# Two transformer layers: modulated norms, attention with pooling, gated convolutional feed-forward

A Trainium2 kernel in raw Bass, and a series of changes to it. Each change is traced through the code, then its result is given.

The kernel carries 640 tokens of 1024 features through two layers, each a list of 128-column weight units that TensorE multiplies with split operands (`whi`, `wlo` against `hh`, `hl`). SP streams raw weights in, ScalarE makes the high parts and VectorE the low parts, and these two engines empty the PSUM banks `bankA` and `bankB`, while GpSimd handles pooling and staging. At the start, `mod_blocks` computes the modulation from `wmod` while `x` is loaded, squared and reduced for norm 0. A norm passes from `square` to `stat`, `deviation`, `reciprocal`, `spread` and `scale_row`. The engines are ordered by hand-counted semaphores, some of which start with a credit that TensorE adds with `pe.sem_inc`.

## The inputs

The reference program's inputs, by name, type and shape:

~~~text
x_prompt: float32 [1, 128, 1024]
x_sample: float32 [1, 512, 1024]
cache_b_k: float32 [1, 1, 128, 4, 64]
cache_b_v: float32 [1, 1, 128, 4, 64]
cache_c_k: float32 [1, 1, 128, 2, 64]
cache_c_v: float32 [1, 1, 128, 2, 64]
cache_d_k: float32 [1, 1, 128, 8, 64]
cache_d_v: float32 [1, 1, 128, 8, 64]
c: float32 [1, 1024]
c_ctx: float32 [1024]
w_mod: float32 [2, 1024, 6144]
b_mod: float32 [2, 6144]
g_mix_pre: float32 [2, 1024]
g_mix_post: float32 [2, 1024]
g_ffn_pre: float32 [2, 1024]
g_ffn_post: float32 [2, 1024]
w_in_even: float32 [1, 1024, 1536]
w_pool: float32 [1, 4, 64, 64]
pool_scale: float32 [1, 256]
g_q_b: float32 [1, 64]
g_k_b: float32 [1, 64]
w_in_odd: float32 [1, 1024, 2304]
sink_c: float32 [1, 8]
rpb_d: float32 [1, 8, 15, 31]
w_mix_out: float32 [2, 1024, 1024]
w_ffn_in: float32 [2, 1024, 5632]
w_ffn_conv: float32 [2, 3, 5632]
w_ffn_out: float32 [2, 2816, 1024]
~~~

## The kernel

This version passes the check below. Parts that the changes do not touch are left out, as marked.

~~~python
from contextlib import ExitStack
import concourse.bass as bass
from concourse import mybir
from concourse.alu_op_type import AluOpType as ALU
F32 = mybir.dt.float32
F32R = mybir.dt.float32r
ACT = mybir.ActivationFunctionType
AX = mybir.AxisListType
P = 128
D = 1024
KD = D // P
NS = 512
NP = 128
NT = NS + NP
HT = NT // 2
DH = 64
SCALE = DH ** -0.5
BIG = 3e38
EPS = 1e-6
FH = 11
PAD = 8
AW = PAD + NS + 2 * PAD + NP + PAD
AP0 = PAD + NS + 2 * PAD
UW = 1 + NS + 2 + NP + 1
UP0 = 1 + NS + 2
CW = UW - 2
CP0 = UP0 - 1
SLOT = FH * P
CTX0, PR0 = NS, NS + NP
POOL_STEPS = 18
RPB = 15 * 64
UNITS = {}
NU = 0
for _l, _in in ((0, 12), (1, 18)):
    for _kind, _count in (("in", _in), ("mix", 8), ("fin0", 22), ("fout0", 8), ("fin1", 22), ("fout1", 8)):
        UNITS[(_l, _kind)] = (NU, _count)
        NU += _count
PHASES = list(UNITS)
JOBS = 10
PAIRS = ([("B", it, i) for it in range(3) for i in range(2)],
         [(kind, it, i) for kind in "CD" for it in range(2) for i in range(2)])
class Job:
    def __init__(self, kind, it, pair, t, half, index, latent, staged):
        self.kind, self.it, self.pair, self.t, self.half = kind, it, pair, t, half
        self.index = index
# ... lines 46 to 74 left out
UNITS_OF = attention_units()
def kchunks(phase):
    return FH if phase[1].startswith("fout") else KD
def program(nc, a, o):
    with ExitStack() as ctx:
        place = [16512]
        def at(name, shape, dt, byte):
            return nc.alloc_sbuf_tensor_at(name, shape, dt, offset=byte)
        def sb(name, shape, dt=F32):
            n = 4
            for s in shape[1:]:
                n *= s
            t = at(name, shape, dt, place[0])
            place[0] += (n + 31) // 32 * 32
            return t
        def sem(name):
            return ctx.enter_context(nc.semaphore(name))
# ... lines 92 to 133 left out
        def over(name, shape, dt=F32):
            n = 4
            for s in shape[1:]:
                n *= s
            t = at(name, shape, dt, pos[0])
            pos[0] += n
            return t
# ... lines 141 to 161 left out
        yf = y[:, :, :].rearrange("p k n -> p (k n)")
        def ring(base, n, width, where=work):
            return [where[:, base + i * width:base + (i + 1) * width] for i in range(n)]
        sq = ring(0, 2, NT)
        tn = ring(1280, 2, NT)
        hf = ring(2560, 2, NT)
        ub = ring(0, 2, UW)
        cb = ring(2 * UW, 2, CW)
        sg = work[:, 2 * UW + 2 * CW:2 * UW + 3 * CW]
        fft = work[:, 2 * UW + 3 * CW:2 * UW + 3 * CW + NT]
        mraw = [work[:, i * 1024:(i + 1) * 1024] for i in range(4)]
        apad = ring(0, 2, AW)
        ptmp = ring(2 * AW, 2, AW)
# ... lines 175 to 184 left out
        ps = ctx.enter_context(nc.psum_tensor("ps", [P, 8, 512], F32))
# ... lines 186 to 200 left out
        s_fa = sem("first_half_read")
        s_fb = sem("second_half_read")
        s_const = sem("constants_loaded")
        s_ctx = sem("cached_context_loaded")
        s_ctx1 = sem("cached_context_1_loaded")
        s_cvec = sem("c_loaded")
        s_xk = [sem(f"x_loaded_{k}") for k in range(KD)]
        s_azero = sem("pool_pads_zeroed")
        s_uzero = sem("conv_pads_zeroed")
        s_csilu = sem("c_activated")
        s_cwide = sem("wide_c_loaded")
        s_cwsilu = sem("wide_c_activated")
        s_mch = [sem("mod_chunk_loaded_0"), sem("mod_chunk_loaded_1")]
# ... lines 214 to 278 left out
        def slot(t, s, k):
            return t[:, s, k * P:(k + 1) * P]
        CONSTS = [("cos", cos[:, :]), ("sin", sin[:, :]), ("maskd", maskd[:, :]),
# ... lines 282 to 286 left out
        def chunk(t, k):
            return t[:, bass.ds(k, 1), :].rearrange("p a n -> p (a n)")
        def part(t, k, f, n):
            return t[:, bass.ds(k, 1), f:f + n].rearrange("p a n -> p (a n)")
        turned_probs = [ps[:, 4, :], ps[:, 7, :]]
        values_bank = ps[:, 6, :]
        def scores_of(job, c0, c1):
            return psf[:, 1024 * job.half + c0:1024 * job.half + c1]
        def mod_col(layer, part, stream):
            c = 48 * layer + 8 * part
            return mod[:, stream, c:c + KD]
        SEG = ((0, 0, NS), (1, NS, NT))
        def norm_index(layer, which):
            return 4 * layer + which
        @block.sync
        def _(sp):
            w8, w11 = a["w8"], a["w11"]
            def load(src, s, width):
                return sp.dma_start(raw[:, s, 0:width], src.rearrange("a p n -> (a p) n")).then_inc(s_raw[s], 16)
            sp.dma_start(cvec[:, :], a["cvec"]).then_inc(s_cvec, 16)
            for s in range(4):
                sp.dma_start(mraw[s], a["wmod"][s]).then_inc(s_mraw[s], 16)
            for m in range(4, 16):
                sp.wait_ge(s_mlo, m - 3)
                sp.dma_start(mraw[m % 4], a["wmod"][m]).then_inc(s_mraw[m % 4], 16)
                if m < 12:
                    k = m - 4
                    sp.dma_start(x[:, k, :], a["x"][:, k * NT:(k + 1) * NT]).then_inc(s_xk[k], 16)
                if m >= 14:
                    load(w8[m - 14:m - 13], m - 14, KD * P)
            sp.dma_start(cwide0[:, :, :].rearrange("p a n -> p (a n)"), a["cwide"]).then_inc(s_cwide, 16)
            def wide(n, s, src, idx, kk):
                sp.wait_ge(s_lo, n - 1)
                load(src[bass.ds(idx, 1)], s, kk * P)
            def chunk_in(m, b, ring):
                sp.dma_start(ring[b], a["wmodt"][bass.ds(m, 1)].rearrange("a p n -> (a p) n")).then_inc(s_mch[b], 16)
            for b in range(2):
                chunk_in(b, b, ring0)
# ... lines 325 to 406 left out
            for k in range(KD):
                sp.wait_ge(s_tu, 56 + k + 3)
                sp.dma_start(o["x"][:, k * NT:(k + 1) * NT], x[:, k, :]).then_inc(s_outx, 16)
            sp.wait_ge(s_out, 16 * 4)
            sp.wait_ge(s_outx, 16 * KD)
        @block.scalar
        def _(act):
            def hi(s, kk, pair):
                act.wait_ge(s_raw[s], 16 * pair + 16)
                act.wait_ge(s_unit, 2 * pair + (s + 1))
                nc.scalar.activation(whi[:, s, 0:kk * P], raw[:, s, 0:kk * P], ACT.Copy).then_inc(s_hi, 1)
            def pairs(phase, evac):
                u0, n = UNITS[phase]
                nxt = PHASES.index(phase) + 1
                kk = kchunks(phase)
                knext = kchunks(PHASES[nxt]) if nxt < len(PHASES) else None
                def body(h, k2):
                    for s in range(2):
                        act.wait_ge(s_unit, 2 * h + (u0 + s + 3))
                        if k2 is not None:
                            hi(s, k2, h + (u0 // 2 + 1))
                        evac(h, s, 2 * h + (u0 + s))
                return body, n // 2, kk, knext
            def run(phase, evac):
                body, n, kk, knext = pairs(phase, evac)
                if knext == kk:
                    with act.Fori(0, n) as h:
                        body(h, kk)
                else:
                    with act.Fori(0, n - 1) as h:
                        body(h, kk)
                    body(n - 1, knext)
            def copy_a(dst, s, scale=1.0):
                nc.scalar.activation(dst, bankA[s], ACT.Copy, scale=scale).then_inc(s_fa, 1)
            def square(k, n, src, s):
                act.wait_ge(s_stat, k + (8 * n + 1))
                act.nop(nofuse=True)
                nc.scalar.activation(sq[s], src, ACT.Square).then_inc(s_sq, 1)
            def deviation(n):
                act.wait_ge(s_stat, 8 * n + 10)
                if n:
                    act.wait_ge(s_row, n)
                nc.scalar.activation(std[:, 0:5], token_sums[:, :, 0], ACT.Sqrt, bias=EPS).then_inc(s_std, 1)
            def load_sqrt():
                nc.scalar.activation(std[:, 5:6], ident[:, 0:1], ACT.Sqrt, bias=EPS)
            def pre_norm(layer, which, begun=False):
                n = norm_index(layer, which)
                part = 0 if which == 0 else 3
                hidx = 8 * (2 * layer + which // 2)
                if not begun:
                    deviation(n)
                with act.Fori(0, KD // 2) as h:
                    for s in range(2):
                        act.wait_ge(s_t, 2 * h + (8 * n + s + 1))
                        act.wait_ge(s_hl, 2 * h + (hidx + s + 1))
                        for st, f, t in SEG:
                            last = nc.scalar.activation(
                                hf[s][:, f:t], tn[s][:, f:t], ACT.Identity,
                                scale=coef[:, layer, st, which, bass.ds(2 * h + s, 1)],
                                bias=mod_col(layer, part, st)[:, bass.ds(2 * h + s, 1)])
                        last.then_inc(s_tu, 1)
                        act.wait_ge(s_tu, 2 * h + (8 * n + s + 3))
                        nc.scalar.activation(chunk(hh, 2 * h + s), hf[s], ACT.Copy).then_inc(s_hh, 1)
            def post_norm(layer, which, squares):
                n = norm_index(layer, which)
                if layer == 0:
                    act.wait_ge(s_mused, 26 if which == 1 else 80)
                deviation(n)
                if squares:
                    with act.Fori(0, 4) as h:
                        for s in range(2):
                            act.wait_ge(s_tu, 2 * h + (8 * n + s + 3))
                            square(2 * h + s, n + 1, chunk(x, 2 * h + s), s)
            act.wait_ge(s_cvec, 16)
# ... lines 481 to 484 left out
            for m in range(16):
                act.wait_ge(s_mraw[m % 4], 16 * (m // 4) + 16)
                act.wait_ge(s_mod, m + 1)
                nc.scalar.activation(mh[:, m % 2, :], mraw[m % 4], ACT.Copy).then_inc(s_mhi, 1)
                if m == 4:
                    act.wait_ge(s_const, 16 * n_const)
                    load_sqrt()
                k = m - 6
                if 0 <= k < KD:
                    act.wait_ge(s_xk[k], 16)
                    act.wait_ge(s_stat, k + 1)
                    act.nop(nofuse=True)
                    nc.scalar.activation(sq_first[k % 2], x[:, k, :], ACT.Square).then_inc(s_sq, 1)
                if m == 14:
                    deviation(0)
            for s in range(2):
                hi(s, KD, 0)
            act.wait_ge(s_mlo, 16)
            act.wait_ge(s_coef, 2)
            pre_norm(0, 0, True)
            def wide_silu(cwide, n):
                act.wait_ge(s_cwide, 16 * n)
                nc.scalar.activation(cwide[:, :, :], cwide[:, :, :], ACT.Silu).then_inc(s_cwsilu, 1)
            wide_silu(cwide0, 1)
            load_sqrt()
            def unit_pair(pair, dsts, k2=KD, scale=1.0):
                for s in range(2):
                    act.wait_ge(s_unit, 2 * pair + (s + 3))
                    hi(s, k2, pair + 1)
                    copy_a(dsts[s], s, scale)
            def value_pair(pair, v, col):
                act.wait_ge(s_unit, 2 * pair + 4)
                for s in range(2):
                    hi(s, KD, pair + 1)
                nc.scalar.activation(v[:, 0:2, bass.ds(col, 2 * P)], ps[:, 0, :], ACT.Copy).then_inc(s_fa, 2)
            act.wait_ge(s_azero, 1)
            unit_pair(0, [apad[s][:, PAD:PAD + HT] for s in range(2)])
            def head_pair(pair, gain):
                for s in range(2):
                    c = 2 * pair + (s - 2)
                    act.wait_ge(s_unit, 2 * pair + (s + 3))
                    hi(s, KD, pair + 1)
                    nc.scalar.activation(part(qk, c, 0, HT), bankA[s], ACT.Copy, scale=gain)
                    nc.scalar.activation(part(y, c, 0, HT), bankA[s], ACT.Square)
                    act.wait_ge(s_fb, 2 * pair + (s + 3))
                    nc.scalar.activation(part(y, c, HT, HT), bankB[s], ACT.Square).then_inc(s_fa, 1)
            act.wait_ge(s_small, 1)
# ... lines 532 to 555 left out
            def attention(layer):
                for unit in UNITS_OF[layer]:
                    for job in unit:
                        exponent(job)
                    for job in unit:
                        copy_turned(job)
# ... lines 562 to 570 left out
            for c in range(2):
                act.wait_ge(s_otp, c + 1)
                for f, src in ((0, turned[c]), (NS, turned_ctx[c])):
                    n = NS if f == 0 else NP
                    nc.scalar.activation(y[:, c, f:f + n], src, ACT.Copy, scale=pscale[:, c:c + 1]).then_inc(s_pf, 1)
            attention(0)
            act.wait_ge(s_pf, 4)
            def mix_in_hi(layer):
                act.wait_ge(s_oe, (30, 70)[layer])
                for c in range(KD):
                    nc.scalar.activation(hh[:, c, :], y[:, c, :], ACT.Copy).then_inc(s_oth, 1)
                load_sqrt()
            mix_in_hi(0)
            def y_phase(phase, norm, copies, squares):
                u0, n = UNITS[phase]
                def f(h, s, u):
                    if copies:
                        copy_a(part(y, 2 * h + s, 0, HT), s)
                    if squares:
                        act.wait_ge(s_fa, u + 3)
                        act.wait_ge(s_fb, u + 3)
                        square(2 * h + s, norm, chunk(y, 2 * h + s), s)
                run(phase, f)
            def ffn_half(layer, half):
                phase = (layer, f"fin{half}")
                u0 = UNITS[phase][0]
                f0 = 22 * layer + FH * half
                def f(h, s, u):
                    fp = h + f0
                    act.wait_ge(s_cv, 2 * h + (2 * f0 + s + 1))
                    copy_a(ub[s][:, 1:1 + HT], s)
                    act.wait_ge(s_fa, u + 3)
                    act.wait_ge(s_fb, u + 3)
                    if s == 0:
                        act.wait_ge(s_sg, fp + 1)
                    act.wait_ge(s_ffm, fp + 1)
                    nc.scalar.activation(cb[s], ub[s][:, 1:1 + CW], ACT.Copy,
                                         scale=wconv[:, bass.ds(2 * h + (2 * f0 + s), 1), 1]).then_inc(s_c1, 1)
                    if s == 1:
                        act.wait_ge(s_cv, 2 * h + (2 * f0 + 3))
                        nc.scalar.activation(sg, cb[0], ACT.Silu).then_inc(s_sg, 1)
                        act.wait_ge(s_ffm, fp + 2)
                        nc.scalar.activation(ffh[:, bass.ds(h, 1), :].rearrange("p a n -> p (a n)"), fft,
                                             ACT.Copy).then_inc(s_ffh, 1)
                run(phase, f)
# ... lines 616 to 662 left out
        def _(dve):
            V = nc.vector
            def lo(s, kk, u):
                dve.wait_ge(s_hi, u + 1)
                V.tensor_tensor(wlo[:, s, 0:kk * P], raw[:, s, 0:kk * P], whi[:, s, 0:kk * P].bitcast(F32),
                                ALU.subtract).then_inc(s_lo, 1)
# ... lines 669 to 675 left out
            def finish_mod(m, c0, c1, biased, parts):
# ... lines 677 to 680 left out
                for layer, w in parts:
                    for st in range(2):
                        V.scalar_tensor_tensor(out=coef[:, layer, st, w, :], in0=mod_col(layer, (1, 2, 4, 5)[w], st),
                                               scalar=1.0 if w % 2 == 0 else 0.0, in1=gains[:, layer, w, :],
                                               op0=ALU.add, op1=ALU.mult).then_inc(s_coef, 1)
            def run(phase, evac, after=None):
                u0, n = UNITS[phase]
                nxt = PHASES.index(phase) + 1
                kk = kchunks(phase)
                knext = kchunks(PHASES[nxt]) if nxt < len(PHASES) else None
                def body(h, k2, extra):
                    for s in range(2):
                        u = 2 * h + (u0 + s)
                        dve.wait_ge(s_unit, u + 3)
                        evac(h, s, u, lambda: lo(s, k2, u + 2) if k2 is not None else None)
                        if extra is not None:
                            extra(h, s)
                if knext == kk and after is None:
                    with dve.Fori(0, n // 2) as h:
                        body(h, kk, None)
                else:
                    with dve.Fori(0, n // 2 - 1) as h:
                        body(h, kk, after)
                    body(n // 2 - 1, knext, after)
            def copy_b(dsts, s, scale=None):
                f = 0
                for dst in dsts:
                    n = HT if len(dsts) == 1 else (NS - HT, NP)[f > 0]
                    if scale is None:
                        last = V.tensor_copy(dst, bankB[s][:, f:f + n])
                    else:
                        last = V.tensor_scalar(dst, bankB[s][:, f:f + n], scale, None, ALU.mult)
                    f += n
                last.then_inc(s_fb, 1)
            def unit_pair(pair, dsts, k2=KD, after=None, scale=None):
                for s in range(2):
                    dve.wait_ge(s_unit, 2 * pair + (s + 3))
                    copy_b(dsts[s], s, scale)
                    lo(s, k2, 2 * pair + (s + 2))
                    if after is not None:
                        after(pair, s)
            def reciprocal(n):
                dve.wait_ge(s_std, n + 1)
                V.reciprocal(std[:, 0:5], std[:, 0:5]).then_inc(s_rec, 1)
            def scale_row(n, src, k, s):
                dve.wait_ge(s_row, n + 1)
                dve.wait_ge(s_tu, k + (8 * n + 1))
                V.tensor_tensor(tn[s], chunk(src, k), inverse_rows, ALU.mult).then_inc(s_t, 1)
            def rows_then(n, src, use, begun=False):
                for s in range(2):
                    if not begun:
                        scale_row(n, src, s, s)
                with dve.Fori(0, KD // 2 - 1) as h:
                    for s in range(2):
                        use(2 * h + s, s)
                        scale_row(n, src, 2 * h + (s + 2), s)
                for s in range(2):
                    use(KD - 2 + s, s)
            def pre_norm(layer, which, begun=False):
                n = norm_index(layer, which)
                hidx = 8 * (2 * layer + which // 2)
                if not begun:
                    reciprocal(n)
                def low(k, s):
                    dve.wait_ge(s_hh, k + (hidx + 1))
                    V.tensor_tensor(chunk(hl, k), hf[s], chunk(hh, k).bitcast(F32), ALU.subtract).then_inc(s_hl, 1)
                rows_then(n, x, low, begun)
            def post_norm(layer, which):
                n = norm_index(layer, which)
                reciprocal(n)
                def add(k, s):
                    dve.wait_ge(s_t, k + (8 * n + 1))
                    for st, f, t in SEG:
                        xs = part(x, k, f, t - f)
                        last = V.scalar_tensor_tensor(
                            out=xs, in0=tn[s][:, f:t], scalar=coef[:, layer, st, which, bass.ds(k, 1)],
                            in1=xs, op0=ALU.mult, op1=ALU.add)
                    last.then_inc(s_tu, 1)
                rows_then(n, y, add)
            dve.wait_ge(s_cst, 1)
            V.tensor_tensor(cst[:, :, 2:4], csilu[:, :].rearrange("p (k s) -> p k s", s=2), cst[:, :, 0:2].bitcast(F32),
                            ALU.subtract).then_inc(s_cst, 1)
            def mod_rows(n, b):
                dve.wait_ge(s_mod, 4 * n + 6)
                dve.wait_ge(s_mt, n + 1)
                V.tensor_copy(mrow[b], ps[0:4, 2 + b, :]).then_inc(s_mrow, 1)
            def mod_blocks(h, first=False):
                for b in range(2):
                    for s in range(4):
                        dve.wait_ge(s_mhi, 8 * h + (4 * b + s + 1))
                        V.tensor_tensor(ml[:, s % 2, :], mraw[s], mh[:, s % 2, :].bitcast(F32),
                                        ALU.subtract).then_inc(s_mlo, 1)
                        if s == 1 and not (first and b == 0):
                            mod_rows(2 * h + (b - 1), 1 - b)
            mod_blocks(0, True)
            mod_blocks(1)
            reciprocal(0)
            mod_rows(3, 1)
            for s in range(2):
                scale_row(0, x, s, s)
            dve.wait_ge(s_mt, 4 + 2)
            dve.wait_ge(s_const, 16 * n_const)
            V.tensor_scalar(gqk[:, 0:1], gqk[:, 0:1], -SCALE, None, ALU.mult).then_inc(s_small, 1)
            V.tensor_scalar(sink, sink, -1.0, None, ALU.mult).then_inc(s_small, 1)
            V.memset(spare[:, 0:1], 0.0).then_inc(s_zero, 1)
            for st in range(2):
                V.tensor_tensor(mod[:, st, 0:16], ps[:, 1, 0:32].rearrange("p (c s) -> p s c", s=2)[:, st, :],
                                bmod[:, 0:16], ALU.add).then_inc(s_modb, 1)
            dve.wait_ge(s_modb, 2)
            for st in range(2):
                V.scalar_tensor_tensor(out=coef[:, 0, st, 0, :], in0=mod_col(0, 1, st), scalar=1.0, in1=gains[:, 0, 0, :],
                                       op0=ALU.add, op1=ALU.mult).then_inc(s_coef, 1)
            for s in range(2):
                lo(s, KD, s)
            pre_norm(0, 0, True)
            def value_pair(pair, v, col):
                dve.wait_ge(s_unit, 2 * pair + 4)
                V.tensor_copy(v[:, 2:4, bass.ds(col, 2 * P)], ps[:, 1, :].rearrange("p (t n) -> p t n", t=2))
                V.tensor_copy(v[:, 5, bass.ds(col, 2 * P)], ps[:, 2, 0:2 * P]).then_inc(s_fb, 2)
                for s in range(2):
                    lo(s, KD, 2 * pair + (s + 2))
            dve.wait_ge(s_azero, 1)
            def early(s):
                mod_chunk(s, s, 1, ring0, cwide0, product0)
            def first_early():
                for s in range(2):
                    dve.wait_ge(s_unit, s + 3)
                    copy_b((apad[s][:, PAD + HT:PAD + NS], apad[s][:, AP0:AP0 + NP]), s)
                    lo(s, KD, s + 2)
                    if s == 0:
                        dve.wait_ge(s_cwsilu, 1)
                    early(s)
            first_early()
            def rope(c, r, s, temps):
# ... lines 815 to 817 left out
                V.stream_shuffle(swapped, rows, [i ^ 1 for i in range(32)]).then_inc(s_fsh, 1)
                V.tensor_tensor(straight, rows, cos[:, :], ALU.mult).then_inc(s_ft2, 1)
                dve.wait_ge(s_fsh, r + 1)
                V.tensor_tensor(swapped, swapped, sin[:, :], ALU.mult).then_inc(s_ft1, 1)
# ... lines 822 to 881 left out
            def copy_turned(unit):
                a, b = unit
                dve.wait_ge(s_pt, b.index + 1)
                if a.unit:
                    dve.wait_ge(s_o, a.unit)
                V.tensor_copy(pts[:, :, NS:NT], ps[:, 5, 0:2 * NP].rearrange("p (h n) -> p h n", h=2)).then_inc(s_ptb, 1)
# ... lines 888 to 914 left out
            def prepare_attention(n, slots):
                for i, (slot_, chunk_) in enumerate(slots):
                    dve.wait_ge(s_kh, 2 * n + i + 1)
                    V.tensor_tensor(kl[:, slot_, :], qk[:, chunk_, :], kh[:, slot_, :].bitcast(F32),
                                    ALU.subtract).then_inc(s_kl, 1)
# ... lines 920 to 923 left out
            def mix_in_lo(layer):
                def low(c):
                    dve.wait_ge(s_oth, KD * layer + c + 1)
                    V.tensor_tensor(hl[:, c, :], y[:, c, :], hh[:, c, :].bitcast(F32), ALU.subtract).then_inc(s_otl, 1)
                for c in range(KD):
                    low(c)
            mix_in_lo(0)
            def y_phase(phase, add, mods=None):
# ... lines 932 to 934 left out
                if add:
                    dve.wait_ge(s_fa, u0 + 2)
                    dve.wait_ge(s_fb, u0 + 2)
                def f(h, s, u, split):
                    if add:
                        ya = part(y, 2 * h + s, 0, HT)
                        yb = part(y, 2 * h + s, HT, HT)
                        V.tensor_tensor(ya, bankA[s], ya, ALU.add).then_inc(s_fa, 1)
                        V.tensor_tensor(yb, bankB[s], yb, ALU.add).then_inc(s_fb, 1)
                    else:
                        copy_b([part(y, 2 * h + s, HT, HT)], s)
                    split()
                def after(h, s):
                    if not (isinstance(h, int) and 2 * h + s == n - 1):
                        mods(2 * h, s)
                run(phase, f, after if mods is not None else None)
            def ffn_half(layer, half, mods=None):
                f0 = 22 * layer + FH * half
                def after(h, s):
                    if s == 1:
                        mods(h)
                def f(h, s, u, split):
                    fp = h + f0
                    cu = 2 * h + (2 * f0 + s)
                    dve.wait_ge(s_cv, cu + 1)
                    copy_b([ub[s][:, 1 + HT:1 + NS], ub[s][:, UP0:UP0 + NP]], s)
                    split()
                    dve.wait_ge(s_c1, cu + 1)
                    V.scalar_tensor_tensor(out=cb[s], in0=ub[s][:, 0:CW], scalar=wconv[:, bass.ds(cu, 1), 0], in1=cb[s],
                                           op0=ALU.mult, op1=ALU.add).then_inc(s_c2, 1)
                    dve.wait_ge(s_c2, cu + 1)
                    V.scalar_tensor_tensor(out=cb[s], in0=ub[s][:, 2:UW], scalar=wconv[:, bass.ds(cu, 1), 2], in1=cb[s],
                                           op0=ALU.mult, op1=ALU.add).then_inc(s_cv, 1)
                    if s == 1:
                        dve.wait_ge(s_cv, cu + 3)
                        dve.wait_ge(s_sg, fp + 2)
                        dve.wait_ge(s_ffl, fp + 1)
                        V.tensor_tensor(fft[:, 0:NS], sg[:, 0:NS], cb[1][:, 0:NS], ALU.mult)
                        V.tensor_tensor(fft[:, NS:NT], sg[:, CP0:CW], cb[1][:, CP0:CW], ALU.mult).then_inc(s_ffm, 1)
                        dve.wait_ge(s_ffh, fp + 1)
                        V.tensor_tensor(chunk(ffl, h), fft, chunk(ffh, h).bitcast(F32), ALU.subtract).then_inc(s_ffl, 1)
                run((layer, f"fin{half}"), f, after if mods is not None else None)
            def mods_mix(i, s):
                for b in range(2):
                    mod_chunk(2 * i + (2 * s + 12 + b), b, i + (s + (5, 9)[b]), ring0, cwide0, product0)
            def mods_fin(m0, n0):
                return lambda h: mod_chunk(h + m0, 1, h + n0, ring1, cwide1, product1)
            def mods_fout(m0, n0, n1):
                def f(i, s):
                    for b in range(2):
                        mod_chunk(2 * i + (2 * s + m0 + 2 + b), b, i + (s + 1 + (n0, n1)[b]), ring1, cwide1, product1)
                return f
# ... lines 987 to 1015 left out
            def rope_plain(c, r, s):
                dve.wait_ge(s_fa, c + (2 * p1 + 3))
                dve.wait_ge(s_fb, c + (2 * p1 + 3))
                rope(c, r, s, rope_temps[1])
            def qk_pair(h, first, scale=None):
                unit_pair(h + (p1 + first // 2), [(part(qk, 2 * h + (first + s), HT, NS - HT),
                                                   part(qk, 2 * h + (first + s), PR0, NP)) for s in range(2)],
                          scale=scale)
# ... lines 1024 to 1051 left out
        def _(pool):
            G = nc.gpsimd
            def stage_k(slot_, chunk_, before):
                G.tensor_copy(kh[:, slot_, :], chunk(qk, chunk_)).then_inc(s_stage, 1)
                pool.wait_ge(s_stage, before + 1)
                G.tensor_tensor(kl[:, slot_, :], chunk(qk, chunk_), kh[:, slot_, :].bitcast(F32),
                                ALU.subtract).then_inc(s_stage, 1)
            staged = [0]
            def stage(kind, it, i, free):
                before = staged[0]
                qc = {"B": 2 + it + 3 * i, "C": 2 * it + i, "D": 2 * it + 4 + i}[kind]
                if free:
                    pool.wait_ge(s_sc, free)
                if kind == "D":
                    pool.wait_ge(s_stage, before)
                    stage_k(i, 2 * it + 8 + i, before)
                    before += 2
                    pool.wait_ge(s_stage, before)
                pieces = ((0, 0, NS), (NS, PR0, NP))
                for f, src, w in pieces:
                    G.tensor_copy(qh[:, i, f:f + w], qk[:, qc, src:src + w]).then_inc(s_stage, 1)
                pool.wait_ge(s_stage, before + 2)
                pool.nop(nofuse=True)
                for f, src, w in pieces:
                    G.tensor_tensor(ql[:, i, f:f + w], qk[:, qc, src:src + w], qh[:, i, f:f + w].bitcast(F32),
                                    ALU.subtract).then_inc(s_stage, 1)
                staged[0] = before + 4
# ... lines 1079 to 1088 left out
            def step(ins):
                steps[0] += 1
                ins.then_inc(s_pool, 1)
                pool.wait_ge(s_pool, steps[0])
            for c in range(2):
                pool.wait_ge(s_fa, c + 3)
                pool.wait_ge(s_fb, c + 3)
                t0, t1 = ptmp
                step(G.tensor_tensor(t0[:, 1:AW], apad[c][:, 0:AW - 1], apad[c][:, 1:AW], ALU.add))
# ... lines 1098 to 1110 left out
            assert steps[0] == POOL_STEPS
            pool.wait_ge(s_fro, 8 + 2)
            pool.wait_ge(s_unit, 12 + 2)
            for it in range(3):
                for i in range(2):
                    stage("B", it, i, JOBS * (2 * it + i - 1) if it else 0)
            pool.wait_ge(s_stage, 24)
            pool.wait_ge(s_unit, UNITS[(1, "in")][0] + 2)
            pool.dma_start(qk[:, 8:13, CTX0:PR0], a["kctx1"]).then_inc(s_ctx1, 16)
            pool.dma_start(v1[:, 4, :], a["vctx1"]).then_inc(s_ctx1, 16)
            pool.wait_ge(s_hl, 24 + 2)
            def load_bias(e, head):
                pool.dma_start(erow[e], a["rpb"][head]).then_inc(s_eload[e], 16)
            def mask_bias(e, n):
                pool.wait_ge(s_eload[e], 16 * n)
                r = erow[e].rearrange("p (r c) -> p r c", c=64)
                G.tensor_tensor(r, maskd[:, :].unsqueeze(1).to_broadcast([P, 15, 64]), r,
                                ALU.subtract).then_inc(s_e, 1)
            for e in range(4):
                load_bias(e, e)
            pool.wait_ge(s_again, 48)
            pool.wait_ge(s_fro, 13 + 2)
            pool.wait_ge(s_unit, UNITS[(1, "mix")][0] + 2)
            for i in range(2):
                stage("C", 0, i, 0)
# ... lines 1136 to 1141 left out
            for i in range(2):
                pool.wait_ge(s_neg, JOBS * (10 + i + 1))
                for half in range(2):
                    load_bias(2 * i + half, 4 + 2 * i + half)
                stage("D", 1, i, JOBS * (10 + i + 1))
                pool.wait_ge(s_stage, staged[0])
                for half in range(2):
                    mask_bias(2 * i + half, 2)
        @block.tensor
        def _(pe):
            T = nc.tensor
            for s, credit in ((s_unit, 2), (s_fa, 2), (s_fb, 2), (s_mod, 2), (s_mt, 2), (s_stat, 2), (s_tu, 2), (s_hl, 2),
                              (s_fro, 2), (s_cv, 2), (s_sg, 1), (s_ffm, 1), (s_ffl, 1)):
                pe.sem_inc(s, credit)
            def unit(s, u, kk, hi, lo):
                pe.wait_ge(s_lo, u + 1)
                pe.wait_ge(s_fa, u + 1)
                pe.wait_ge(s_fb, u + 1)
                for k in range(kk):
                    for n, (w, h) in enumerate(((whi, hi), (whi, lo), (wlo, hi))):
                        st, sp_ = k == 0 and n == 0, k == kk - 1 and n == 2
                        T.matmul(bankA[s], slot(w, s, k), h[:, k, 0:HT], start=st, stop=sp_)
                        last = T.matmul(bankB[s], slot(w, s, k), h[:, k, HT:NT], start=st, stop=sp_)
                last.then_inc(s_unit, 1)
            def first_down(u, f0):
                pe.wait_ge(s_lo, u + 1)
                pe.wait_ge(s_fa, u + 1)
                pe.wait_ge(s_fb, u + 1)
                for k in range(FH):
                    pe.wait_ge(s_ffl, f0 + k + 2)
                    for n, (w, h) in enumerate(((whi, ffh), (whi, ffl), (wlo, ffh))):
                        st, sp_ = k == 0 and n == 0, k == FH - 1 and n == 2
                        T.matmul(bankA[0], slot(w, 0, k), h[:, k, 0:HT], start=st, stop=sp_)
                        last = T.matmul(bankB[0], slot(w, 0, k), h[:, k, HT:NT], start=st, stop=sp_)
                last.then_inc(s_unit, 1)
# ... lines 1177 to 1187 left out
            def pair_v(u, between=None):
                pe.wait_ge(s_lo, u + 2)
                pe.wait_ge(s_fa, u + 2)
                pe.wait_ge(s_fb, u + 2)
                for t in range(5):
                    out = ps[:, t // 2, t % 2 * 2 * P:(t % 2 + 1) * 2 * P].rearrange("p (a n) -> p a n", a=2)
# ... lines 1194 to 1197 left out
                    if t == 2 and between is not None:
                        between()
                last.then_inc(s_unit, 2)
            def dense(s, u):
                unit(s, u, KD, hh, hl)
            def stat(n, k, s):
                first, last = (k == 0, k == KD - 1) if isinstance(k, int) else (False, False)
                if first and n:
                    pe.wait_ge(s_std, n)
                pe.wait_ge(s_sq, k + (8 * n + 1))
                for t in range(5):
                    ins = T.matmul(token_sums[:, t, :], sq[s][:, t * P:(t + 1) * P], onesd[:, :], start=first and t in (0, 4),
                                   stop=last and t in (3, 4))
                ins.then_inc(s_stat, 1)
            def spread(n):
                pe.wait_ge(s_rec, n + 1)
                if n:
                    pe.wait_ge(s_t, 8 * n)
                for t in range(5):
                    ins = T.matmul(inverse_rows[:, t * P:(t + 1) * P], std[:, t:t + 1].to_broadcast([P, P]), ident[:, :],
                                   start=True, stop=True)
                ins.then_inc(s_row, 1)
            pe.wait_ge(s_cst, 2)
            def mod_turn(n, b):
                pe.wait_ge(s_mrow, n + 1)
                for j in range(4):
                    last = T.matmul(ps[:, 1, 8 * n + 2 * j:8 * n + 2 * j + 2], mrow[b][:, j * P:(j + 1) * P],
                                    sel[:, :], start=True, stop=True)
                last.then_inc(s_mt, 1)
            def mod_blocks(h, first=False):
                for b in range(2):
                    for s in range(4):
                        pe.wait_ge(s_mlo, 8 * h + (4 * b + s + 1))
                        for kk in range(2):
                            k = 2 * s + kk
                            T.matmul(ps[0:4, 2 + b, :], cst[:, k, :], mh[:, s % 2, kk * 512:(kk + 1) * 512],
                                     start=k == 0, stop=False)
                            last = T.matmul(ps[0:4, 2 + b, :], cst[:, k, :], ml[:, s % 2, kk * 512:(kk + 1) * 512],
                                            start=False, stop=k == KD - 1)
                        last.then_inc(s_mod, 1)
                        if first and b == 0 and s == 3:
                            pe.wait_ge(s_const, 16 * n_const)
                        if s == 2 and not (first and b == 0):
                            mod_turn(2 * h + (b - 1), 1 - b)
                        m = 8 * h + 4 * b + s
                        if 6 <= m < 6 + KD:
                            first_stat(m - 6)
            def first_stat(k):
                pe.wait_ge(s_sq, k + 1)
                for t in range(5):
                    ins = T.matmul(token_sums[:, t, :], sq_first[k % 2][:, t * P:(t + 1) * P], onesd[:, :],
                                   start=k == 0 and t in (0, 4), stop=k == KD - 1 and t in (3, 4))
                ins.then_inc(s_stat, 1)
# ... lines 1251 to 1254 left out
            def dense_pairs(u0, n):
                with pe.Fori(0, n) as h:
                    for s in range(2):
                        dense(s, 2 * h + (u0 + s))
# ... lines 1259 to 1350 left out
            for c in range(2):
                T.matmul(turned[c], wpool[:, c, :], icnt[c][:, 0:NS], start=True, stop=True)
                T.matmul(turned_ctx[c], wpool[:, c, :], icnt[c][:, NS:NT], start=True, stop=True).then_inc(s_otp, 1)
            pe.wait_ge(s_kl, 2)
            attention(0, v0)
            def mix_pair(layer):
                u0 = UNITS[(layer, "mix")][0]
                pe.wait_ge(s_lo, u0 + 2)
                pe.wait_ge(s_fa, u0 + 2)
                pe.wait_ge(s_fb, u0 + 2)
                for k in range(KD):
                    pe.wait_ge(s_otl, KD * layer + k + 1)
                    pair_chunk(k)
            mix_pair(0)
            def y_units(phase, n):
                u0, _ = UNITS[phase]
                def one(h, s):
                    if phase[1] == "mix":
                        dense(s, 2 * h + (u0 + s))
                    else:
                        unit(s, 2 * h + (u0 + s), FH, ffh, ffl)
                if phase[1] != "mix":
                    first_down(u0, 22 * phase[0] + FH)
                    one(0, 1)
                stat(n, 0, 0)
                with pe.Fori(1, 3) as h:
                    one(h, 0)
                    stat(n, 2 * h - 1, 1)
                    one(h, 1)
                    stat(n, 2 * h, 0)
                one(3, 0)
# ... lines 1382 to 1404 left out
            def stats(n):
                for k in range(KD):
                    stat(n, k, k % 2)
                spread(n)
# ... lines 1409 to 1425 left out
def kernel(x_prompt, x_sample, cache_b_k, cache_b_v, cache_c_k, cache_c_v, cache_d_k, cache_d_v,
# ... lines 1427 to 1438 left out
    def units(w):
        k, n = w.shape
        return w.reshape(k // P, P, n // P, P).transpose(2, 1, 0, 3).reshape(n // P, P, k)
    def feature_major(t):
        return t.T.reshape(-1, P, t.shape[0]).transpose(1, 0, 2)
    def cols(vec):
        return vec.reshape(-1, P).T
# ... lines 1446 to 1498 left out
    small_in = np.concatenate([cols(pool_scale[0]), np.tile(g_q_b[0], 2)[:, None], np.tile(g_k_b[0], 2)[:, None],
# ... lines 1500 to 1523 left out
    ins = {n: nc.dram_tensor(f"in_{n}", t.shape, F32, kind="ExternalInput").ap() for n, t in arrays.items()}
    outs = {n: nc.dram_tensor(f"out_{n}", s, F32, kind="ExternalOutput").ap() for n, s in shapes.items()}
    program(nc, ins, outs)
    r = run(nc, [{f"in_{n}": t for n, t in arrays.items()}], core_ids=[0]).results[0]
    def token_major(t):
        return t.transpose(2, 1, 0).reshape(t.shape[2], -1)
# ... lines 1530 to 1537 left out
~~~

## The check

Each version is built for the chip and then run in the instruction-level simulator with its race detector on. The run must end, and the outputs must be finite and agree with the reference within bounds. A version can fail by a data race (a PSUM bank conflict among them), a semaphore race, a deadlock, NaN or inf, wrong values, a read of memory that it has not written, or a refusal by the build. The simulator fills memory that was never written with NaN and refuses most reads of bytes that still belong to an earlier tile.

## Change 1, to the kernel above

~~~diff
--- before.py
+++ after.py
@@ -744,7 +744,7 @@
                 def low(k, s):
                     dve.wait_ge(s_hh, k + (hidx + 1))
                     V.tensor_tensor(chunk(hl, k), hf[s], chunk(hh, k).bitcast(F32), ALU.subtract).then_inc(s_hl, 1)
-                rows_then(n, x, low, begun)
+                rows_then(n, x, low)
             def post_norm(layer, which):
                 n = norm_index(layer, which)
                 reciprocal(n)
@@ -763,7 +763,7 @@
             def mod_rows(n, b):
                 dve.wait_ge(s_mod, 4 * n + 6)
                 dve.wait_ge(s_mt, n + 1)
-                V.tensor_copy(mrow[b], ps[0:4, 2 + b, :]).then_inc(s_mrow, 1)
+                V.tensor_copy(mrow[b], ps[0:4, 5 + b, :]).then_inc(s_mrow, 1)
             def mod_blocks(h, first=False):
                 for b in range(2):
                     for s in range(4):
~~~

VectorE's `pre_norm` no longer passes `begun` to `rows_then`, so `scale_row` runs again for the first two chunks, and `mod_rows` copies from bank `5 + b` of `ps`. Two things are to be checked: whether `s_t` still stands for the `tn` chunk that each of its waiters takes it for, and whether `mod_rows` reads the bank into which TensorE's `mod_blocks` accumulates.

Ahead of `pre_norm(0, 0, True)` VectorE runs `scale_row(0, x, s, s)` for both values of `s`, which takes `s_t` to 2. With `begun` left False, `rows_then` issues both again, to 4. ScalarE waits for `s_t` at `2 * h + (8 * n + s + 1)`, which is 3 for chunk 2, so the repeat of chunk 0 meets a wait meant for chunk 2. That is a fault, but it lies behind `mod_blocks(0, True)` on VectorE's in-order queue.

TensorE's `mod_blocks` accumulates into `ps[0:4, 2 + b, :]`, banks 2 and 3. `mod_rows(0, 0)` runs at `b == 1`, `s == 1`, once `s_mod` reaches 6 and bank 2 is complete, but it copies `ps[0:4, 5, :]`.

By then `s_mlo` is at most 6, so TensorE is let through blocks 0 to 5 only. `first_stat(0)` follows block 6, `mod_turn(0, 0)` needs this copy's own `s_mrow`, and `spread` needs `reciprocal(0)`, which VectorE issues later. The copy therefore reads a bank 5 that the kernel has not written.

Verdict: it reads memory that it has not written, or goes out of bounds.

Result: the version read memory that it had not written, or went out of bounds.

~~~text
RuntimeError: Attempt to read data for psum tensor ps (id: 1) accessed memory that's uninitialized
~~~

## Change 2, to the kernel above

~~~diff
--- before.py
+++ after.py
@@ -204,7 +204,7 @@
         s_ctx = sem("cached_context_loaded")
         s_ctx1 = sem("cached_context_1_loaded")
         s_cvec = sem("c_loaded")
-        s_xk = [sem(f"x_loaded_{k}") for k in range(KD)]
+        s_x = sem("x_loaded")
         s_azero = sem("pool_pads_zeroed")
         s_uzero = sem("conv_pads_zeroed")
         s_csilu = sem("c_activated")
@@ -311,7 +311,7 @@
                 sp.dma_start(mraw[m % 4], a["wmod"][m]).then_inc(s_mraw[m % 4], 16)
                 if m < 12:
                     k = m - 4
-                    sp.dma_start(x[:, k, :], a["x"][:, k * NT:(k + 1) * NT]).then_inc(s_xk[k], 16)
+                    sp.dma_start(x[:, k, :], a["x"][:, k * NT:(k + 1) * NT]).then_inc(s_x, 16)
                 if m >= 14:
                     load(w8[m - 14:m - 13], m - 14, KD * P)
             sp.dma_start(cwide0[:, :, :].rearrange("p a n -> p (a n)"), a["cwide"]).then_inc(s_cwide, 16)
@@ -449,12 +449,11 @@
                 nc.scalar.activation(std[:, 0:5], token_sums[:, :, 0], ACT.Sqrt, bias=EPS).then_inc(s_std, 1)
             def load_sqrt():
                 nc.scalar.activation(std[:, 5:6], ident[:, 0:1], ACT.Sqrt, bias=EPS)
-            def pre_norm(layer, which, begun=False):
+            def pre_norm(layer, which):
                 n = norm_index(layer, which)
                 part = 0 if which == 0 else 3
                 hidx = 8 * (2 * layer + which // 2)
-                if not begun:
-                    deviation(n)
+                deviation(n)
                 with act.Fori(0, KD // 2) as h:
                     for s in range(2):
                         act.wait_ge(s_t, 2 * h + (8 * n + s + 1))
@@ -491,7 +490,7 @@
                     load_sqrt()
                 k = m - 6
                 if 0 <= k < KD:
-                    act.wait_ge(s_xk[k], 16)
+                    act.wait_ge(s_x, 16 * KD if k == KD - 1 else 16 * (k + 1))
                     act.wait_ge(s_stat, k + 1)
                     act.nop(nofuse=True)
                     nc.scalar.activation(sq_first[k % 2], x[:, k, :], ACT.Square).then_inc(s_sq, 1)
@@ -501,7 +500,7 @@
                 hi(s, KD, 0)
             act.wait_ge(s_mlo, 16)
             act.wait_ge(s_coef, 2)
-            pre_norm(0, 0, True)
+            pre_norm(0, 0)
             def wide_silu(cwide, n):
                 act.wait_ge(s_cwide, 16 * n)
                 nc.scalar.activation(cwide[:, :, :], cwide[:, :, :], ACT.Silu).then_inc(s_cwsilu, 1)
~~~

The eight semaphores `s_xk` become one `s_x` that all loads of `x` raise, and ScalarE's `pre_norm(0, 0)` now calls `deviation(0)` itself. Two things are to be checked: whether `s_x` at `16 * (k + 1)` proves that `x[:, k, :]` has landed, and whether `std` and `s_std` hold what `reciprocal` and `spread` expect when `deviation(0)` runs at both places.

SP issues `x[:, k, :]` at `m = k + 4`, ahead of `wmod[k + 6]`. ScalarE waits for `s_x` at `m = k + 6`, after its `s_mraw` wait for that block. Both transfers have 128 partitions, which the DMA page of the Trainium skill spreads over 16 engines, each posting its increment only after all its earlier writes. The sixteen posts for `wmod[k + 6]` prove that chunk `k` landed.

`deviation(0)` raises `s_std` to 1 at `m == 14`, and `pre_norm(0, 0)` raises it to 2. That second write of `std` sits behind `s_coef` at 2, hence behind `spread(0)`, and harms no reader of norm 0.

In norm 1, `reciprocal(1)` waits for `s_std` at 2 and is let go without `deviation(1)`. It raises `s_rec` to 2. `spread(1)` needs that and `s_t` at 8, which norm 0 supplied. `deviation(1)` waits for `s_stat` at 18 and `s_row` at 1, and neither comes from `spread(1)`. Its write of `std[:, 0:5]` is unordered with the matmuls reading `std[:, t:t + 1]`.

Verdict: it fails with a data race.

Result: the version failed with a data race.

~~~text
RaceCondition: Single-core race (core 0)
WRITE(std_82) without proper synchronization with prior op READ(std_82) which is PE instruction #2102, but this WRITE is only synchronized with PE instructions through #2101.
Prior Instruction I-9083 :  PE Matmult wait:S[normed_ready]>=8 out=[dt.float32@ps_set+2048:[[4096, 128], [1, 128]]] in=[dt.float32@ident_67_set:[[128, 128], [1, 128]], dt.float32@std_82_set:[[8, 128], [0, 128]]] start_tensor_calc=True stop_tensor_calc=True tile_size=(128, 128) tile_position=(0, 0) 
Current Instruction I-1326 : ACT Activation wait:S[reciprocal_row_spread]>=1 out=[dt.float32@std_82_set:[[8, 128], [1, 5]]] in=[dt.float32@ps_set+3072:[[4096, 128], [128, 5]], 0.000001, 1, 0] func=ActivationFunctionType.Sqrt  update:S[deviation_ready]++1
~~~

## Change 3, to the kernel above

~~~diff
--- before.py
+++ after.py
@@ -204,7 +204,7 @@
         s_ctx = sem("cached_context_loaded")
         s_ctx1 = sem("cached_context_1_loaded")
         s_cvec = sem("c_loaded")
-        s_xk = [sem(f"x_loaded_{k}") for k in range(KD)]
+        s_x = sem("x_loaded")
         s_azero = sem("pool_pads_zeroed")
         s_uzero = sem("conv_pads_zeroed")
         s_csilu = sem("c_activated")
@@ -311,7 +311,7 @@
                 sp.dma_start(mraw[m % 4], a["wmod"][m]).then_inc(s_mraw[m % 4], 16)
                 if m < 12:
                     k = m - 4
-                    sp.dma_start(x[:, k, :], a["x"][:, k * NT:(k + 1) * NT]).then_inc(s_xk[k], 16)
+                    sp.dma_start(x[:, k, :], a["x"][:, k * NT:(k + 1) * NT]).then_inc(s_x, 16)
                 if m >= 14:
                     load(w8[m - 14:m - 13], m - 14, KD * P)
             sp.dma_start(cwide0[:, :, :].rearrange("p a n -> p (a n)"), a["cwide"]).then_inc(s_cwide, 16)
@@ -491,7 +491,7 @@
                     load_sqrt()
                 k = m - 6
                 if 0 <= k < KD:
-                    act.wait_ge(s_xk[k], 16)
+                    act.wait_ge(s_x, 16 * KD if k == KD - 1 else 16 * (k + 1))
                     act.wait_ge(s_stat, k + 1)
                     act.nop(nofuse=True)
                     nc.scalar.activation(sq_first[k % 2], x[:, k, :], ACT.Square).then_inc(s_sq, 1)
~~~

The eight per-chunk semaphores `s_xk` are replaced by one semaphore `s_x`, on which ScalarE waits for a running count. Two things are to be checked: whether a count of `16 * (k + 1)` on `s_x` can be reached only once `x[:, k, :]` has landed whole, and whether `scale_row` reads `x` only behind the full count of `16 * KD`.

SP issues the load of `x[:, k, :]` at `m = k + 4`, and ScalarE waits for it at `m = k + 6`, when later loads may already be raising `s_x`. Taken alone, `16 * (k + 1)` could mix their increments with missing ones of load `k`. In the same turn, however, ScalarE has first waited on `s_mraw[m % 4]` for `wmod[k + 6]`, which SP issued after load `k`; `s_mlo` allows one such load per slot.

Both transfers have 128 partitions. On the DMA page of the Trainium skill such a transfer runs on 16 engines, each consuming its ring in order, and an engine's increment lands only after all its earlier writes. Sixteen increments for `wmod[k + 6]` therefore prove that every share of chunk `k` landed.

`scale_row` waits for `s_row` at 1, `spread(0)` for `s_rec`, `reciprocal(0)` for `s_std`, and `deviation(0)` for `s_stat` at 10, two of credit and eight `first_stat` calls. Each of these needs its chunk's square, issued behind its `s_x` wait. The last wait is 128, all eight loads.

Verdict: it passes the check.

Result: the version passed the check.

## Change 4, to the kernel above

~~~diff
--- before.py
+++ after.py
@@ -36,6 +36,7 @@
         UNITS[(_l, _kind)] = (NU, _count)
         NU += _count
 PHASES = list(UNITS)
+ADDED = ((0, "fout1"), (1, "mix"), (1, "fout1"))
 JOBS = 10
 PAIRS = ([("B", it, i) for it in range(3) for i in range(2)],
          [(kind, it, i) for kind in "CD" for it in range(2) for i in range(2)])
@@ -165,6 +166,7 @@
         sq = ring(0, 2, NT)
         tn = ring(1280, 2, NT)
         hf = ring(2560, 2, NT)
+        acc = tn[0]
         ub = ring(0, 2, UW)
         cb = ring(2 * UW, 2, CW)
         sg = work[:, 2 * UW + 2 * CW:2 * UW + 3 * CW]
@@ -427,21 +429,25 @@
                             hi(s, k2, h + (u0 // 2 + 1))
                         evac(h, s, 2 * h + (u0 + s))
                 return body, n // 2, kk, knext
-            def run(phase, evac):
+            def run(phase, evac, first=None):
                 body, n, kk, knext = pairs(phase, evac)
+                h0 = 0
+                if first is not None:
+                    h0 = 1
+                    pairs(phase, first)[0](0, kk)
                 if knext == kk:
-                    with act.Fori(0, n) as h:
+                    with act.Fori(h0, n) as h:
                         body(h, kk)
                 else:
-                    with act.Fori(0, n - 1) as h:
+                    with act.Fori(h0, n - 1) as h:
                         body(h, kk)
                     body(n - 1, knext)
             def copy_a(dst, s, scale=1.0):
                 nc.scalar.activation(dst, bankA[s], ACT.Copy, scale=scale).then_inc(s_fa, 1)
-            def square(k, n, src, s):
+            def square(k, n, src, s, out=None):
                 act.wait_ge(s_stat, k + (8 * n + 1))
                 act.nop(nofuse=True)
-                nc.scalar.activation(sq[s], src, ACT.Square).then_inc(s_sq, 1)
+                nc.scalar.activation(sq[s] if out is None else out, src, ACT.Square).then_inc(s_sq, 1)
             def deviation(n):
                 act.wait_ge(s_stat, 8 * n + 10)
                 if n:
@@ -590,7 +596,13 @@
                         act.wait_ge(s_fa, u + 3)
                         act.wait_ge(s_fb, u + 3)
                         square(2 * h + s, norm, chunk(y, 2 * h + s), s)
-                run(phase, f)
+                def first(h, s, u):
+                    if copies:
+                        copy_a(part(y, s, 0, HT), s)
+                    act.wait_ge(s_fa, u + 3)
+                    act.wait_ge(s_fb, u + 3)
+                    square(s, norm, chunk(y, s), s, acc if s == 0 else sq[s])
+                run(phase, f, first if phase in ADDED else None)
             def ffn_half(layer, half):
                 phase = (layer, f"fin{half}")
                 u0 = UNITS[phase][0]
@@ -702,6 +714,17 @@
                     with dve.Fori(0, n // 2 - 1) as h:
                         body(h, kk, after)
                     body(n // 2 - 1, knext, after)
+            def run_all(phase, evac, after):
+                u0, n = UNITS[phase]
+                nxt = PHASES.index(phase) + 1
+                k2 = kchunks(phase)
+                for k in range(n):
+                    h, s = k // 2, k % 2
+                    if k == n - 2:
+                        k2 = kchunks(PHASES[nxt]) if nxt < len(PHASES) else None
+                    dve.wait_ge(s_unit, u0 + k + 3)
+                    evac(h, s, u0 + k, lambda: lo(s, k2, u0 + k + 2) if k2 is not None else None)
+                    after(h, s)
             def copy_b(dsts, s, scale=None):
                 f = 0
                 for dst in dsts:
@@ -947,7 +970,21 @@
                 def after(h, s):
                     if not (isinstance(h, int) and 2 * h + s == n - 1):
                         mods(2 * h, s)
-                run(phase, f, after if mods is not None else None)
+                def add_square(k, s):
+                    norm = norm_index(phase[0], 1 if phase[1] == "mix" else 3)
+                    dve.wait_ge(s_sq, k + (8 * norm + 1))
+                    dve.wait_ge(s_stat, k + (8 * norm + 1))
+                    V.tensor_tensor(acc, acc, sq[s], ALU.add).then_inc(s_stat, 1)
+                def after_added(h, s):
+                    k = 2 * h + s
+                    if mods is not None and k < n - 1:
+                        mods(2 * h, s)
+                    if 0 < k < n - 1:
+                        add_square(k, s)
+                if phase in ADDED:
+                    run_all(phase, f, after_added)
+                else:
+                    run(phase, f, after if mods is not None else None)
             def ffn_half(layer, half, mods=None):
                 f0 = 22 * layer + FH * half
                 def after(h, s):
@@ -1209,6 +1246,14 @@
                     ins = T.matmul(token_sums[:, t, :], sq[s][:, t * P:(t + 1) * P], onesd[:, :], start=first and t in (0, 4),
                                    stop=last and t in (3, 4))
                 ins.then_inc(s_stat, 1)
+            def stat_added(n):
+                pe.wait_ge(s_stat, 8 * n + 2 + 6)
+                pe.wait_ge(s_std, n)
+                for t in range(5):
+                    ins = T.matmul(token_sums[:, t, :], acc[:, t * P:(t + 1) * P], onesd[:, :], start=t in (0, 4),
+                                   stop=False)
+                ins.then_inc(s_stat, 1)
+                stat(n, KD - 1, 1)
             def spread(n):
                 pe.wait_ge(s_rec, n + 1)
                 if n:
@@ -1372,6 +1417,13 @@
                 if phase[1] != "mix":
                     first_down(u0, 22 * phase[0] + FH)
                     one(0, 1)
+                if phase in ADDED:
+                    with pe.Fori(1, 4) as h:
+                        for s in range(2):
+                            one(h, s)
+                    stat_added(n)
+                    spread(n)
+                    return
                 stat(n, 0, 0)
                 with pe.Fori(1, 3) as h:
                     one(h, 0)
~~~

In the three `ADDED` phases VectorE sums the squares of chunks 0 to 6 into `acc`, which TensorE reduces once before chunk 7. Two things are to be checked: whether `s_stat`, raised by `add_square` and `stat_added`, reaches each awaited count only after the work it stands for, and whether `acc`, which is `tn[0]`, shares no bytes with live data in those phases.

`s_stat` enters norm `n` at `8 * n + 2`, which lets ScalarE square chunk 0 into `acc` and chunk 1 into `sq[1]`. `add_square(k, s)` waits for `s_sq` at `8 * n + k + 1`, the square of chunk `k`, and for `s_stat` at the same number, the previous add or, for chunk 1, the entry count. Six adds reach `8 * n + 8`. `square` needs `8 * n + k + 1`, so it refills `sq[s]` only after the add of chunk `k - 1`. `stat_added` waits for `8 * n + 8` and raises `8 * n + 9`; `stat` for chunk 7 waits for its square and raises `8 * n + 10`, which `deviation` awaits.

`acc` is columns 1280 to 1919 of `work`, under `ub[1]` (644 to 1287) and `cb[0]` (1288 to 1929). In `fout1`, ScalarE first writes it after the first unit, and `first_down` has waited for the last `s_ffl`, which ends the use of both. In `(1, "mix")`, ScalarE's own reads of `tn[0]` in `pre_norm(1, 0)` come earlier on its queue and are covered by its own `s_tu` waits there, and the first unit follows the `s_otl` waits of `mix_pair`, behind VectorE's earlier work. Afterwards `scale_row` waits for `spread(n)`, whose matmuls complete behind `stat_added`.

Verdict: it passes the check.

Result: the version passed the check.

## Change 5, on top of change 4

~~~diff
--- before.py
+++ after.py
@@ -167,6 +167,7 @@
         tn = ring(1280, 2, NT)
         hf = ring(2560, 2, NT)
         acc = tn[0]
+        gated_home = {1: tn[1], 3: hf[1], 5: tn[1]}
         ub = ring(0, 2, UW)
         cb = ring(2 * UW, 2, CW)
         sg = work[:, 2 * UW + 2 * CW:2 * UW + 3 * CW]
@@ -779,7 +780,22 @@
                             out=xs, in0=tn[s][:, f:t], scalar=coef[:, layer, st, which, bass.ds(k, 1)],
                             in1=xs, op0=ALU.mult, op1=ALU.add)
                     last.then_inc(s_tu, 1)
-                rows_then(n, y, add)
+                def gated(k, home):
+                    dve.wait_ge(s_tu, 8 * n + k)
+                    for st, f, t in SEG:
+                        last = V.scalar_tensor_tensor(
+                            out=home[:, f:t], in0=part(y, k, f, t - f), scalar=coef[:, layer, st, which, k:k + 1],
+                            in1=inverse_rows[:, f:t], op0=ALU.mult, op1=ALU.mult)
+                    last.then_inc(s_t, 1)
+                for k in (0, 2, 4):
+                    scale_row(n, y, k, 0)
+                    gated(k + 1, gated_home[k + 1])
+                    dve.wait_ge(s_tu, 8 * n + k + 2)
+                    add(k, 0)
+                for k in (6, 7):
+                    scale_row(n, y, k, k - 6)
+                for k in (6, 7):
+                    add(k, k - 6)
             dve.wait_ge(s_cst, 1)
             V.tensor_tensor(cst[:, :, 2:4], csilu[:, :].rearrange("p (k s) -> p k s", s=2), cst[:, :, 0:2].bitcast(F32),
                             ALU.subtract).then_inc(s_cst, 1)
@@ -1152,9 +1168,16 @@
                 for i in range(2):
                     stage("B", it, i, JOBS * (2 * it + i - 1) if it else 0)
             pool.wait_ge(s_stage, 24)
+            def post_norm(n):
+                for k in (1, 3, 5):
+                    pool.wait_ge(s_t, 8 * n + k + 1)
+                    pool.wait_ge(s_tu, 8 * n + k + 2)
+                    G.tensor_tensor(chunk(x, k), chunk(x, k), gated_home[k], ALU.add).then_inc(s_tu, 1)
+            post_norm(1)
             pool.wait_ge(s_unit, UNITS[(1, "in")][0] + 2)
             pool.dma_start(qk[:, 8:13, CTX0:PR0], a["kctx1"]).then_inc(s_ctx1, 16)
             pool.dma_start(v1[:, 4, :], a["vctx1"]).then_inc(s_ctx1, 16)
+            post_norm(3)
             pool.wait_ge(s_hl, 24 + 2)
             def load_bias(e, head):
                 pool.dma_start(erow[e], a["rpb"][head]).then_inc(s_eload[e], 16)
@@ -1184,6 +1207,8 @@
                 pool.wait_ge(s_stage, staged[0])
                 for half in range(2):
                     mask_bias(2 * i + half, 2)
+            for n in (5, 7):
+                post_norm(n)
         @block.tensor
         def _(pe):
             T = nc.tensor
~~~

In `post_norm`, chunks 1, 3 and 5 are scaled and gated by VectorE into `gated_home`, and GpSimd adds them to `x`. Two things are to be checked: whether `s_tu`, now raised by two engines, reaches each count only after the chunk it stands for is updated, and whether each `gated_home` buffer is rewritten only after GpSimd has read it.

`s_tu` enters norm `n` at `8 * n + 2`, and `add(0, 0)` raises it to `8 * n + 3`. GpSimd's chunk 1 waits for that count and for `s_t` at `8 * n + 2`, which `gated` raised, and brings `s_tu` to `8 * n + 4`. The line `dve.wait_ge(s_tu, 8 * n + k + 2)` holds `add(2, 0)` until then. So it goes on: chunk 2 raises to 5 above `8 * n`, chunk 3 to 6, chunk 4 to 7, chunk 5 to 8. `scale_row` for chunk 7 waits for `8 * n + 8` ahead of both last adds, which raise 9 and 10. Each count has one possible raiser, and `8 * n + k + 3` means chunk `k` is updated.

`gated_home` gives `tn[1]` to chunks 1 and 5. `gated` for chunk 5 follows VectorE's wait for `8 * n + 4`, GpSimd's finished chunk 1. `scale_row` for chunk 7 rewrites `tn[1]` behind `8 * n + 8`, GpSimd's chunk 5. `hf[1]` serves chunk 3 alone, and VectorE awaits `8 * n + 6` before the next norm's rows, whose `s_t` ScalarE needs to write `hf[1]`.

Verdict: it passes the check.

Result: the version passed the check.
